# A change to a kernel

A Trainium2 kernel in Tile for eight cores. Each change is traced through the code before it is run; then its result is given, and at the end why.

## The inputs

From the reference program:

~~~python
D_MODEL = 1024
BATCH = 1
SEQ = 256
DEPTH = 2
N_A = DEPTH // 2
N_B = DEPTH - N_A
N_DENSE = (DEPTH + 1) // 2
N_MOE = DEPTH // 2
LA_HEADS = 8
LA_DK = 128
LA_DV = 128
QK_W = LA_HEADS * LA_DK
V_W = LA_HEADS * LA_DV
QKV_W = 2 * QK_W + V_W
A_PROJ_W = QKV_W + V_W + 2 * LA_HEADS
CONV_W = 4
CHUNK = 64
SW_HEADS = 16
SW_KV_HEADS = 4
SW_GROUP = SW_HEADS // SW_KV_HEADS
SW_HD = 64
Q_W = SW_HEADS * SW_HD
KV_W = SW_KV_HEADS * SW_HD
WINDOW = 128
BLOCK = 128
N_BUCKETS = 32
MAX_DIST = 128
D_FF = 3584
N_EXPERTS = 8
TOP_K = 2
EPS = 1e-6
NEG_INF = -1e30
kernel_name = "yoco_gdn_swa_sink_moe"
_drawn_inputs = setup_float32
def setup_float32(seed: int = 0) -> dict:
    key = jax.random.key(0)
    ks = iter(jax.random.split(key, 32))
    D = D_MODEL
    def nrm(shape, scale):
        return jax.random.normal(next(ks), shape, jnp.float32) * scale
    def gain(shape):
        return 1.0 + nrm(shape, 0.02)
    x = nrm((BATCH, SEQ, D), 1.0)
    a_norm = gain((N_A, D))
    a_w_in = nrm((N_A, D, A_PROJ_W), D ** -0.5)
    a_conv = nrm((N_A, CONV_W, QKV_W), CONV_W ** -0.5)
    a_log_decay = jnp.log(jax.random.uniform(next(ks), (N_A, LA_HEADS), jnp.float32, 1.0, 16.0))
    dt = jnp.exp(jax.random.uniform(next(ks), (N_A, LA_HEADS), jnp.float32,
                                    math.log(1e-3), math.log(1e-1)))
    a_dt_bias = dt + jnp.log(-jnp.expm1(-dt))
    a_out_norm = gain((N_A, LA_DV))
    a_w_out = nrm((N_A, V_W, D), V_W ** -0.5)
    kv_norm = gain((D,))
    kv_w = nrm((D, 2 * KV_W), D ** -0.5)
    k_norm = gain((SW_HD,))
    b_norm = gain((N_B, D))
    b_w_q = nrm((N_B, D, Q_W), D ** -0.5)
    q_norm = gain((N_B, SW_HD))
    b_sinks = nrm((N_B, SW_HEADS), 1.0)
    b_w_o = nrm((N_B, Q_W, D), Q_W ** -0.5)
    rel_bias = nrm((N_BUCKETS, SW_HEADS), 0.5)
    ffn_norm = gain((DEPTH, D))
    dense_w_gate = nrm((N_DENSE, D, D_FF), D ** -0.5)
    dense_w_up = nrm((N_DENSE, D, D_FF), D ** -0.5)
    dense_w_down = nrm((N_DENSE, D_FF, D), D_FF ** -0.5)
    moe_router = nrm((N_MOE, D, N_EXPERTS), D ** -0.5)
    moe_w_gate = nrm((N_MOE, N_EXPERTS, D, D_FF), D ** -0.5)
    moe_w_up = nrm((N_MOE, N_EXPERTS, D, D_FF), D ** -0.5)
    moe_w_down = nrm((N_MOE, N_EXPERTS, D_FF, D), D_FF ** -0.5)
    return {"x": x, "a_norm": a_norm, "a_w_in": a_w_in, "a_conv": a_conv,
            "a_log_decay": a_log_decay, "a_dt_bias": a_dt_bias, "a_out_norm": a_out_norm,
            "a_w_out": a_w_out, "kv_norm": kv_norm, "kv_w": kv_w, "k_norm": k_norm,
            "b_norm": b_norm, "b_w_q": b_w_q, "q_norm": q_norm, "b_sinks": b_sinks,
            "b_w_o": b_w_o, "rel_bias": rel_bias, "ffn_norm": ffn_norm,
            "dense_w_gate": dense_w_gate, "dense_w_up": dense_w_up, "dense_w_down": dense_w_down,
            "moe_router": moe_router, "moe_w_gate": moe_w_gate, "moe_w_up": moe_w_up,
            "moe_w_down": moe_w_down}
def setup_float32(seed=0):
    import zlib
    import numpy as np
    out = dict(_drawn_inputs(seed))
    spreads = {}
    factors = {'k_norm': 4.7, 'b_norm': 5.383, 'q_norm': 8.0, 'b_sinks': 22.081}
    for name, (base, spread) in spreads.items():
        noise = np.random.default_rng([zlib.crc32(name.encode()), seed]).standard_normal(out[name].shape)
        drawn = base * np.exp(spread * noise) if base else spread * noise
        out[name] = __import__('jax').numpy.asarray(drawn.astype(out[name].dtype))
    for name, factor in factors.items():
        out[name] = (out[name] * factor).astype(out[name].dtype)
    return out
def setup_inputs():
    return {k: jnp.asarray(v).astype(jnp.bfloat16) for k, v in setup_float32(0).items()}
~~~

## The kernel

This version passes the check below. Parts that the changes do not touch are left out, as marked.

~~~python
import numpy as np
import concourse.bass as bass
from concourse import mybir
BF = mybir.dt.bfloat16
F16 = mybir.dt.float16
F32 = mybir.dt.float32
I32 = mybir.dt.int32
A = mybir.ActivationFunctionType
OP = mybir.AluOpType
AX = mybir.AxisListType
P = 128
G8 = [list(range(8))]
EPS = 1e-6
def input_shard_spec():
    a = ("core_a", "core_b", "hbm")
    return {
        "moe_w_gate": (None, a, None, None),
        "moe_w_up": (None, a, None, None),
        "moe_w_down": (None, a, None, None),
        "dense_w_gate": (None, None, a),
        "dense_w_up": (None, None, a),
        "dense_w_down": (None, a, None),
# ... lines 23 to 25 left out
    }
def _t5_bucket(dist):
    n = np.maximum(dist, 0)
    safe = np.maximum(n, 1).astype(np.float32)
    large = 16 + (np.log(safe / 16) / np.log(128 / 16) * 16).astype(np.int32)
    large = np.minimum(large, 31)
    return np.where(n < 16, n, large).astype(np.int32)
def _consts():
    i = np.arange(P)
    ident = np.eye(P)
    lev = []
    for l in range(7):
        b = 1 << l
        s, c = i[:, None], i[None, :]
        m = ((c // b) % 2 == 1) & ((s // b) == (c // b) - 1)
        lev.append(m.astype(np.float64))
    tri_strict = (i[:, None] < i[None, :]).astype(np.float64)
    blk = (i[:, None] // 64 == i[None, :] // 64).astype(np.float64)
    c16 = np.concatenate([ident] + lev + [tri_strict, blk], axis=1).astype(np.float16)
    tri_le = (i[:, None] <= i[None, :]).astype(np.float64)
    iota = np.broadcast_to(np.arange(256)[None, :], (P, 256))
    c32 = np.concatenate([ident, tri_le, tri_strict, tri_le * (P ** -0.5), iota], axis=1).astype(np.float32)
    x = np.arange(383) - 127
    dist = 128 - x
# ... lines 50 to 53 left out
    neg = np.where(ok, 0.0, -1e30)[None, :].astype(np.float32)
    return c16, c32, oh[:32].astype(np.float16), neg
def kernel(tc, ins, outs):
    nc = tc.nc
# ... lines 58 to 62 left out
    neg_d = nc.inline_tensor(neg_np, name="negtab")
    pid = nc.partition_id()
    from contextlib import ExitStack
    es = ExitStack()
    with es:
        cp = es.enter_context(tc.sbuf_pool(name="const", bufs=1))
        gp = es.enter_context(tc.sbuf_pool(name="gu", bufs=4))
        pp = es.enter_context(tc.psum_pool(name="ps", bufs=8))
        dr = es.enter_context(tc.tile_pool(name="dr", bufs=1, space=bass.MemoryType.DRAM))
        def ps(name, shape=(P, 512), dt=F32):
            return pp.tile(list(shape), dt, tag="ps", name=name)
        def gate_on(dma, on):
            tc.add_manual_dep(
                dma.ins, on.ins.name,
                mybir.DependencyInfo(mybir.DependencyClass.Sync, mybir.DependencyReason.DATA),
                reason="window")
        nc.scalar.preload_act_table_set("natural_log_exp_and_others")
        wA = es.enter_context(tc.sbuf_pool(name="watt", bufs=1))
        pools = []
        def phase(name, side="right"):
            p = tc.sbuf_pool(name=name, bufs=1, reuse_waits="tile", side=side)
            pools.append(p)
            return p.__enter__()
        def end_phase():
            pools.pop().__exit__(None, None, None)
        wD = phase("dense")
        sp = phase("gdn", "left")
        x = sp.tile([P, 2, 1024], BF, name="x")
        for T in range(2):
            nc.sync.dma_start(out=x[:, T, :], in_=ins["x"][0][T * P:(T + 1) * P, :])
        c16 = cp.tile([P, c16_np.shape[1]], F16, name="c16")
        c32 = cp.tile([P, c32_np.shape[1]], F32, name="c32")
        nc.sync.dma_start(out=c16[:], in_=c16_d[:, :])
        rows = sp.tile([64, P], BF, name="rows")
        nc.vector.memset(rows[:], 0.0)
        win = ins["a_w_in"][0]
        wqkv = sp.tile([P, 8, 3, P], BF, name="wqkv")
# ... lines 100 to 103 left out
        wzba = sp.tile([P, 8, 130], BF, name="wzba")
# ... lines 105 to 117 left out
        bc = sp.tile([P, 4], BF, name="bc")
        nc.gpsimd.dma_start(out=bc[:, 0:1], in_=ins["a_log_decay"][0:1, bass.ds(pid, 1)].partition_broadcast(P))
        nc.gpsimd.dma_start(out=bc[:, 1:2], in_=ins["a_dt_bias"][0:1, bass.ds(pid, 1)].partition_broadcast(P))
        nc.gpsimd.dma_start(out=bc[:, 2:4], in_=ins["b_sinks"][0:1, bass.ds(pid * 2, 2)].partition_broadcast(P))
        rb = sp.tile([32, 2], BF, name="rb")
        nc.gpsimd.dma_start(out=rb[:], in_=ins["rel_bias"][:, bass.ds(pid * 2, 2)])
        xo = sp.tile([32, 1024], BF, name="xo")
        nc.sync.dma_start(out=xo[:], in_=ins["x"][0][bass.ds(pid * 32, 32), :])
        wout = sp.tile([P, 1024], BF, name="wout")
        nc.sync.dma_start(out=wout[:], in_=ins["a_w_out"][0])
        oh = sp.tile([32, 383], F16, name="oh")
        nc.sync.dma_start(out=oh[:], in_=oh_d[:, :])
        neg = sp.tile([P, 383], F32, name="neg")
        nc.sync.dma_start(out=neg[:], in_=neg_d[0:1, :].partition_broadcast(P))
        dgu = wD.tile([P, 8, 2, 448], BF, name="dgu")
        nc.sync.dma_start(out=dgu[:, :, 0, :], in_=ins["dense_w_gate"][0].rearrange("(k p) f -> p k f", p=P))
        nc.sync.dma_start(out=dgu[:, :, 1, :], in_=ins["dense_w_up"][0].rearrange("(k p) f -> p k f", p=P))
        ddn = wD.tile([112, 4, 1024], BF, name="ddn")
        nc.sync.dma_start(out=ddn[:], in_=ins["dense_w_down"][0].rearrange("(k p) f -> p k f", p=112))
        wq = sp.tile([P, 8, P], BF, name="wq")
        nc.sync.dma_start(out=wq[:], in_=ins["b_w_q"][0].rearrange("(k p) f -> p k f", p=P))
        wkk = sp.tile([P, 8, P], BF, name="wkk")
        wv = sp.tile([P, 8, 64], BF, name="wv")
# ... lines 141 to 146 left out
        wo = wA.tile([P, 1024], BF, name="wo")
        nc.sync.dma_start(out=wo[:], in_=ins["b_w_o"][0])
        wr = wA.tile([P, 8, 8], BF, name="wr")
        nc.sync.dma_start(out=wr[:], in_=ins["moe_router"][0].rearrange("(k p) e -> p k e", p=P))
        gu_dmas, gu = [], []
        dn_dmas = []
        def load_gu(i):
            t = gp.tile([P, 2, 8, 512], BF, tag="gu", name=f"gu{i}")
            gu.append(t)
            r = []
            for j, nm in enumerate(("moe_w_gate", "moe_w_up")):
                r.append(nc.sync.dma_start(
                    out=t[:, j], in_=ins[nm][0, 0][:, i * 512:(i + 1) * 512].rearrange("(k p) f -> p k f", p=P)))
            return r
        def load_dn(h, q):
            return nc.sync.dma_start(
                out=dn[h][:, q * 7:(q + 1) * 7, :],
                in_=ins["moe_w_down"][0, 0][q * 896:(q + 1) * 896, h * 512:(h + 1) * 512].rearrange("(k p) f -> p k f", p=P))
        ident = c16[:, 0:128]
        def levT(l):
            return c16[:, 128 * (1 + l):128 * (2 + l)]
        trist16 = c16[:, 128 * 8:128 * 9]
        blk16 = c16[:, 128 * 9:128 * 10]
        id32 = c32[:, 0:128]
        trile32 = c32[:, 128:256]
        mstrict = c32[:, 256:384]
        minclS = c32[:, 384:512]
        iota = c32[:, 512:768]
        onesb = cp.tile([P, P], BF, name="onesb")
        nc.vector.memset(onesb[:], 1.0)
        ones16 = cp.tile([P, P], F16, name="ones16")
        nc.vector.memset(ones16[:], 1.0)
        epsc = cp.tile([P, 1], F32, name="epsc")
        nc.vector.memset(epsc[:], EPS)
        onec = cp.tile([P, 1], F32, name="onec")
        nc.vector.memset(onec[:], 1.0)
        lnsc = cp.tile([P, 1], F32, name="lnsc")
        nc.vector.memset(lnsc[:], float(np.log(P ** -0.5)))
        identb = cp.tile([P, P], BF, name="identb")
        nc.vector.tensor_copy(identb[:], ident)
        def bcast(ap, shape):
            return ap.to_broadcast(shape)
        prow = ps("prow", (P, 64), BF)
        nc.tensor.transpose(prow[:], rows[:], identb[0:64, 0:64])
        cols = cp.tile([P, 64], F32, name="cols")
        nc.vector.tensor_copy(cols[:], prow[:])
        ss = sp.tile([P, 2], F32, name="ss")
        rs = sp.tile([P, 2], F32, name="rs")
        sqj = sp.tile([P, 1024], BF, name="sqj")
        xs = sp.tile([P, 2, 1024], F16, name="xs")
        for T in range(2):
            nc.scalar.activation(sqj[:], x[:, T, :], A.Square, accum_out=ss[:, T:T + 1])
        nc.scalar.activation(rs[:], ss[:], A.Ln, bias=epsc[:], scale=1.0 / 1024)
        nc.scalar.activation(rs[:], rs[:], A.Exp, scale=-0.5)
        for T in range(2):
            nc.vector.tensor_scalar(xs[:, T, :], x[:, T, :], rs[:, T:T + 1], None, op0=OP.mult)
        xnT = sp.tile([P, 8, 256], F16, name="xnT")
        for k2 in range(4):
            pt = ps("pt", (P, 512), F16)
            for kk in range(2):
                for T in range(2):
                    k = k2 * 2 + kk
                    nc.tensor.transpose(pt[:, kk * 256 + T * 128:kk * 256 + T * 128 + 128],
                                        xs[:, T, k * 128:(k + 1) * 128], ident)
            for kk in range(2):
                k = k2 * 2 + kk
                if kk == 0:
                    nc.vector.tensor_scalar(xnT[:, k, :], pt[:, 0:256], cols[:, k:k + 1], None, op0=OP.mult)
                else:
                    nc.scalar.activation(xnT[:, k, :], pt[:, 256:512], A.Copy, scale=cols[:, k:k + 1])
        dcw = sp.tile([P, 3, 4, P], F16, name="dcw")
        for j in range(3):
            for t in range(4):
                nc.gpsimd.tensor_scalar(dcw[:, j, t, :], ident, cols[:, 40 + 4 * j + t:41 + 4 * j + t], None, op0=OP.mult)
        qkvp = sp.tile([P, 3, 260], F16, name="qkvp")
        nc.vector.memset(qkvp[:, :, 0:4], 0.0)
        qkvs = sp.tile([P, 3, 256], F32, name="qkvs")
        for j in range(3):
            pj = ps("pj", (P, 256))
            for k in range(8):
                nc.tensor.matmul(pj[:], wqkv[:, k, j, :], xnT[:, k, :], start=(k == 0), stop=(k == 7))
            nc.scalar.copy(qkvp[:, j, 4:260], pj[:])
            pc = ps("pc", (P, 256))
            for t in range(4):
                nc.tensor.matmul(pc[:], dcw[:, j, t, :], qkvp[:, j, 1 + t:257 + t], start=(t == 0), stop=(t == 3))
            e = sp.tile([P, 256], F32, name="esil", bufs=2)
            nc.scalar.activation(e[:], pc[:], A.Exp, scale=-1.0)
            nc.gpsimd.tensor_scalar(e[:], e[:], 1.0, None, op0=OP.add)
            nc.vector.reciprocal(e[:], e[:])
            nc.vector.tensor_tensor(qkvs[:, j, :], pc[:], e[:], op=OP.mult)
        zt = sp.tile([P, 2, P], F32, name="zt")
        ba = sp.tile([P, 2, 2], F32, name="ba")
        for T in range(2):
# ... lines 240 to 243 left out
            ez = sp.tile([P, P], F32, name="ez", bufs=2)
            nc.scalar.activation(ez[:], pz[:, 0:128], A.Exp, scale=-1.0)
            nc.gpsimd.tensor_scalar(ez[:], ez[:], 1.0, None, op0=OP.add)
            nc.vector.reciprocal(ez[:], ez[:])
            nc.vector.tensor_tensor(zt[:, T, :], pz[:, 0:128], ez[:], op=OP.mult)
        scal = cp.tile([P, 8], F32, name="scal")
        nc.vector.tensor_copy(scal[:, 0:4], bc[:])
        nc.scalar.activation(scal[:, 4:5], scal[:, 0:1], A.Exp)
        beta = sp.tile([P, 2], F32, name="beta")
# ... lines 253 to 255 left out
        u = sp.tile([P, 2], F32, name="u")
        nc.vector.tensor_scalar(u[:], ba[:, 1, :], scal[:, 1:2], None, op0=OP.add)
        ua = sp.tile([P, 2], F32, name="ua")
        nc.scalar.activation(ua[:], u[:], A.Abs)
        nc.scalar.activation(ua[:], ua[:], A.Exp, scale=-1.0)
        nc.scalar.activation(ua[:], ua[:], A.Ln, bias=onec[:])
        nc.vector.scalar_tensor_tensor(u[:], u[:], 0.0, ua[:], op0=OP.max, op1=OP.add)
        g = sp.tile([P, 2], F32, name="g")
        nc.vector.tensor_scalar(g[:], u[:], scal[:, 4:5], -1.0, op0=OP.mult, op1=OP.mult)
        gB = sp.tile([P, 2, P], F32, name="gB")
        bB = sp.tile([P, 2, P], F32, name="bB")
        nc.gpsimd.tensor_copy(gB[:], bcast(g[:].unsqueeze(2), [P, 2, P]))
        nc.gpsimd.tensor_copy(bB[:], bcast(beta[:].unsqueeze(2), [P, 2, P]))
        pG = ps("pG")
        for c in range(2):
            nc.tensor.matmul(pG[:, c * 128:(c + 1) * 128], gB[:, c, :], trile32, start=True, stop=True)
            nc.tensor.matmul(pG[:, 256 + c * 128:384 + c * 128], bB[:, c, :], id32, start=True, stop=True)
        pGc = ps("pGc", (P, 2))
        nc.tensor.matmul(pGc[:], trile32, g[:], start=True, stop=True)
        Gc = sp.tile([P, 2], F32, name="Gc")
        nc.vector.tensor_copy(Gc[:], pGc[:])
        GR = sp.tile([P, 4, P], F32, name="GR")
        nc.vector.tensor_copy(GR[:], pG[:].rearrange("p (a b) -> p a b", a=4))
        D = sp.tile([P, 2, P], F32, name="D")
# ... lines 280 to 282 left out
        DA = sp.tile([P, 2, P], F32, name="DA")
        nc.gpsimd.tensor_tensor(DA[:], D[:], bcast(mstrict.unsqueeze(1), [P, 2, P]), op=OP.mult)
        nc.gpsimd.tensor_tensor(DA[:], DA[:], GR[:, 2:4, :], op=OP.mult)
        DI = sp.tile([P, 2, P], F32, name="DI")
        nc.gpsimd.tensor_tensor(DI[:], D[:], bcast(minclS.unsqueeze(1), [P, 2, P]), op=OP.mult)
        eG1 = sp.tile([P, 2, P], F32, name="eG1")
# ... lines 289 to 291 left out
        ktl = sp.tile([P, 1], F32, name="ktl")
        nc.scalar.activation(ktl[:], Gc[:, 0:1], A.Exp, scale=-1.0, bias=GR[:, 0, 127:128])
        gl1 = None
        sqb = sp.tile([P, 2, 256], BF, name="sqb")
# ... lines 296 to 298 left out
        rqk = sp.tile([P, 2, 256], F32, name="rqk")
        nc.scalar.activation(rqk[:].rearrange("p a b -> p (a b)"), pss[:], A.Ln, bias=epsc[:])
        nc.scalar.activation(rqk[:], rqk[:], A.Exp, scale=-0.5)
        qkn = sp.tile([P, 2, 256], F16, name="qkn")
        nc.vector.tensor_tensor(qkn[:], qkvs[:, 0:2, :], rqk[:], op=OP.mult)
        v16 = sp.tile([P, 256], F16, name="v16")
# ... lines 305 to 307 left out
        AT = sp.tile([P, 2, P], F16, name="AT")
        aT = sp.tile([P, 2, P], F16, name="aT")
# ... lines 310 to 317 left out
        BT = sp.tile([P, 2, 7, P], F16, name="BT")
# ... lines 319 to 325 left out
        ktail = sp.tile([P, P], F16, name="ktail")
        nc.vector.tensor_scalar(ktail[:], ptk[:, 0:128], ktl[:], None, op0=OP.mult)
        vb = sp.tile([P, 2, P], F16, name="vb")
        for c in range(2):
            nc.scalar.activation(vb[:, c, :], ptk[:, 128 + c * 128:256 + c * 128], A.Copy, scale=beta[:, c:c + 1])
        kbeg = sp.tile([P, P], F16, name="kbeg")
        nc.gpsimd.tensor_tensor(kbeg[:], kT[:, 128:256], eG1[:, 0, :], op=OP.mult)
        qe = sp.tile([P, P], F16, name="qe")
        nc.gpsimd.tensor_tensor(qe[:], qT[:, 128:256], eG1[:, 1, :], op=OP.mult)
        XX = sp.tile([P, 2, 2, P], F16, name="XX")
# ... lines 336 to 340 left out
        Y = sp.tile([P, 2, P], F16, name="Y")
        for l in range(1, 7):
            for c in range(2):
                py = ps("py", (P, 128))
# ... lines 345 to 354 left out
        vn = sp.tile([P, 2, P], F16, name="vn")
# ... lines 356 to 360 left out
        st = sp.tile([P, P], F16, name="st")
# ... lines 362 to 364 left out
        r1 = sp.tile([P, P], F16, name="r1")
# ... lines 366 to 373 left out
        so = sp.tile([P, 2], F32, name="so")
        osq = sp.tile([P, P], F32, name="osq")
        oz = sp.tile([P, 2, P], F16, name="oz")
# ... lines 377 to 386 left out
        oT = sp.tile([P, 256], F16, name="oT")
        nc.vector.tensor_scalar(oT[:], pot[:], cols[:, 52:53], None, op0=OP.mult)
        hT = cp.tile([P, 8, 32], F32, name="hT")
        pxo = ps("pxo", (P, 256), BF)
        for k in range(8):
            nc.tensor.transpose(pxo[:, k * 32:(k + 1) * 32], xo[:, k * 128:(k + 1) * 128], identb[0:32, 0:32])
        nc.vector.tensor_copy(hT[:], pxo[:].rearrange("p (k t) -> p k t", k=8))
        rbB = sp.tile([32, 2, P], F16, name="rbB")
        nc.vector.tensor_copy(rbB[:], bcast(rb[:].unsqueeze(2), [32, 2, P]))
        TB = cp.tile([P, 2, 256], F32, name="TB")
        for h in range(2):
            pb = ps("pb", (P, 383))
            nc.tensor.matmul(pb[:], rbB[:, h, :], oh[:], start=True, stop=True)
            fb = sp.tile([P, 383], F32, name="fb", bufs=2)
            nc.vector.tensor_tensor(fb[:], pb[:], neg[:], op=OP.add)
            db = dr.tile([P, 383], F32, name=f"db{h}")
# ... lines 403 to 405 left out
        wqf = wA.tile([P, 8, P], F16, name="wqf")
        nc.gpsimd.tensor_tensor(wqf[:], wq[:], bcast(cols[:, 32:40].unsqueeze(2), [P, 8, P]), op=OP.mult)
        wkf = wA.tile([P, 8, P], F16, name="wkf")
        nc.gpsimd.tensor_tensor(wkf[:], wkk[:], bcast(cols[:, 24:32].unsqueeze(2), [P, 8, P]), op=OP.mult)
        wvf = wA.tile([P, 8, 64], F16, name="wvf")
        nc.gpsimd.tensor_tensor(wvf[:], wv[:], bcast(cols[:, 24:32].unsqueeze(2), [P, 8, 64]), op=OP.mult)
        gq = cp.tile([P, 1], F32, name="gq")
        nc.vector.tensor_scalar(gq[:], cols[:, 53:54], 0.125, None, op0=OP.mult)
        wr32 = cp.tile([P, 8, 8], F32, name="wr32")
        nc.gpsimd.tensor_tensor(wr32[:], wr[:], bcast(cols[:, 16:24].unsqueeze(2), [P, 8, 8]), op=OP.mult)
        def exchange_sum(parts, nm):
            src = cp.tile([P, 8, 8, 32], F16, name="xsrc")
            dst = cp.tile([P, 8, 256], F16, tag="xdst", name="xdst_" + nm)
            for k in range(8):
                p = parts(k)
                pv = p.rearrange("p (s t) -> p s t", s=8)
                if k % 2 == 0:
                    nc.vector.tensor_copy(src[:, :, k, :], pv)
                else:
                    nc.scalar.copy(src[:, :, k, :], pv)
            with tc.collective(replica_groups=G8, shared_outs=[dst[:]], sems=1) as cc:
                inc = cc.remote_dma_broadcast_einops(
                    dst[:], src[:].rearrange("p s k t -> p s (k t)"), remote_sem=cc.sems[0],
                    rearrange="R p S f -> S p R f")
                cc.wait_inc(cc.sems[0], inc, acquire=[dst[:]])
            pe = ps("pe", (P, 256))
            for r in range(8):
                nc.tensor.matmul(pe[:], ident, dst[:, r, :], start=(r == 0), stop=(r == 7))
            return nc.vector.tensor_tensor(hT[:], hT[:], pe[:].rearrange("p (k t) -> p k t", k=8), op=OP.add)
        def rstd_own(nm):
            sq = cp.tile([P, 8, 32], BF, name="sqo")
            nc.vector.tensor_tensor(sq[:], hT[:], hT[:], op=OP.mult)
            pq = ps("pq", (P, 32))
            for k in range(8):
                nc.tensor.matmul(pq[:], onesb[:], sq[:, k, :], start=(k == 0), stop=(k == 7))
            r = cp.tile([P, 32], F32, name="rso")
            nc.scalar.activation(r[:], pq[:], A.Ln, bias=epsc[:], scale=1.0 / 1024)
            nc.scalar.activation(r[:], r[:], A.Exp, scale=-0.5)
            return r
        def allgather(dst, src, pat, sizes=None):
            with tc.collective(replica_groups=G8, shared_outs=[dst], sems=1) as cc:
                inc = cc.remote_dma_broadcast_einops(dst, src, remote_sem=cc.sems[0], repeat=pat, sizes=sizes)
                cc.wait_inc(cc.sems[0], inc, acquire=[dst])
        def silu_mul(out, pg, pu, nm):
            nc.scalar.activation(out, pg, A.Silu)
            return nc.vector.tensor_tensor(out, out, pu, op=OP.mult)
        def parts1(k):
            p = ps("pw", (P, 256))
            nc.tensor.matmul(p[:], wout[:, k * 128:(k + 1) * 128], oT[:], start=True, stop=True)
            return p[:]
        exchange_sum(parts1, "a")
        end_phase()
        dp = phase("dn", "left")
        dnp = pools.pop()
        dn = [dp.tile([P, 28, 512], BF, name=f"dn{h}") for h in range(2)]
        sp = phase("ffn")
        r = rstd_own("f0")
        hg = cp.tile([P, 8, 32], F32, name="hg")
        nc.gpsimd.tensor_tensor(hg[:], hT[:], bcast(cols[:, 8:16].unsqueeze(2), [P, 8, 32]), op=OP.mult)
        hn = cp.tile([P, 8, 32], F16, name="hn")
        nc.vector.tensor_tensor(hn[:], hg[:], bcast(r[:].unsqueeze(1), [P, 8, 32]), op=OP.mult)
        hnA = cp.tile([P, 8, 8, 32], F16, name="hnA", tag="hnA")
        allgather(hnA[:].rearrange("p r k t -> p r (k t)"), hn[:].rearrange("p k t -> p (k t)"), "R p f -> S p R f")
        actT = sp.tile([112, 4, 256], F16, name="actT")
        for f in range(4):
            pgu = ps("pgu", (112, 512))
            for j in range(2):
                for k in range(8):
                    nc.tensor.matmul(pgu[:, j * 256:(j + 1) * 256], dgu[:, k, j, f * 112:(f + 1) * 112],
                                     hnA[:, :, k, :], start=(k == 0), stop=(k == 7))
            sg = sp.tile([112, 256], F32, name="sg", bufs=2)
            nc.scalar.activation(sg[:], pgu[:, 0:256], A.Silu)
            nc.vector.tensor_tensor(actT[:, f, :], sg[:], pgu[:, 256:512], op=OP.mult)
        def parts2(k):
            p = ps("pd", (P, 256))
            for f in range(4):
                nc.tensor.matmul(p[:], ddn[:, f, k * 128:(k + 1) * 128], actT[:, f, :], start=(f == 0), stop=(f == 3))
            return p[:]
        exchange_sum(parts2, "b")
        end_phase()
        end_phase()
        sp = phase("att")
        r = rstd_own("at")
        hr = sp.tile([P, 8, 32], F16, name="hr")
        nc.vector.tensor_tensor(hr[:], hT[:], bcast(r[:].unsqueeze(1), [P, 8, 32]), op=OP.mult)
        hrA = cp.tile([P, 8, 8, 32], F16, name="hrA", tag="hnA")
        allgather(hrA[:].rearrange("p r k t -> p r (k t)"), hr[:].rearrange("p k t -> p (k t)"), "R p f -> S p R f")
        pqk = ps("pqk")
        for j, w in enumerate((wqf, wkf)):
            for k in range(8):
                nc.tensor.matmul(pqk[:, j * 256:(j + 1) * 256], w[:, k, :], hrA[:, :, k, :], start=(k == 0), stop=(k == 7))
        sq2 = sp.tile([P, 512], BF, name="sq2")
        nc.scalar.activation(sq2[:], pqk[:], A.Square)
        pn = ps("pn")
        blkb = cp.tile([P, P], BF, name="blkb")
        nc.vector.tensor_copy(blkb[:], blk16)
        nc.tensor.matmul(pn[:], blkb[:], sq2[:], start=True, stop=True)
        rn = sp.tile([P, 512], F32, name="rn")
        nc.scalar.activation(rn[:], pn[:], A.Ln, bias=epsc[:], scale=1.0 / 64)
        nc.scalar.activation(rn[:], rn[:], A.Exp, scale=-0.5)
        qk = sp.tile([P, 512], F16, name="qk")
        nc.vector.scalar_tensor_tensor(qk[:, 0:256], pqk[:, 0:256], gq[:], rn[:, 0:256], op0=OP.mult, op1=OP.mult)
        nc.vector.scalar_tensor_tensor(qk[:, 256:512], pqk[:, 256:512], cols[:, 54:55], rn[:, 256:512], op0=OP.mult, op1=OP.mult)
        vt = sp.tile([P, 2, 64], F16, name="vt")
        pvv = ps("pvv", (64, 256))
        for k in range(8):
            nc.tensor.matmul(pvv[:], wvf[:, k, :], hrA[:, :, k, :], start=(k == 0), stop=(k == 7))
        vT = sp.tile([64, 256], F16, name="vT")
        nc.scalar.copy(vT[:], pvv[:])
        pvt = ps("pvt", (P, 128), F16)
        for T in range(2):
            nc.tensor.transpose(pvt[:, T * 64:(T + 1) * 64], vT[:, T * 128:(T + 1) * 128], ident[0:64, 0:64])
        nc.scalar.copy(vt[:], pvt[:].rearrange("p (a b) -> p a b", a=2))
        sc = sp.tile([P, 2, 384], F32, name="sc")
        mx = sp.tile([P, 2, 2], F32, name="mx")
        for h in range(2):
            pS = ps("pS", (P, 384))
            hs = slice(h * 64, (h + 1) * 64)
            nc.tensor.matmul(pS[:, 0:256], qk[hs, 128:256], qk[hs, 256:512], start=True, stop=True)
            nc.tensor.matmul(pS[:, 256:384], qk[hs, 0:128], qk[hs, 256:384], start=True, stop=True)
            nc.vector.tensor_tensor(sc[:, h, 0:256], pS[:, 0:256], TB[:, h, :], op=OP.add)
            nc.vector.tensor_tensor(sc[:, h, 256:384], pS[:, 256:384], TB[:, h, 128:256], op=OP.add)
            nc.vector.reduce_max(mx[:, h, 0:1], sc[:, h, 0:256], axis=AX.X)
            nc.vector.reduce_max(mx[:, h, 1:2], sc[:, h, 256:384], axis=AX.X)
            nc.vector.tensor_scalar(mx[:, h, :], mx[:, h, :], scal[:, 2 + h:3 + h], None, op0=OP.max)
        nm = sp.tile([P, 2, 2], F32, name="nm")
        nc.vector.tensor_scalar(nm[:], mx[:], -1.0, None, op0=OP.mult)
        den = sp.tile([P, 2, 2], F32, name="den")
        es_ = sp.tile([P, 2, 2], F32, name="es_")
        pr_ = sp.tile([P, 2, 384], F32, name="pr_")
        for h in range(2):
            nc.scalar.activation(pr_[:, h, 0:256], sc[:, h, 0:256], A.Exp, bias=nm[:, h, 0:1], accum_out=den[:, h, 0:1])
            nc.scalar.activation(pr_[:, h, 256:384], sc[:, h, 256:384], A.Exp, bias=nm[:, h, 1:2], accum_out=den[:, h, 1:2])
            nc.scalar.activation(es_[:, h, :], nm[:, h, :], A.Exp, bias=scal[:, 2 + h:3 + h])
        nc.vector.tensor_tensor(den[:], den[:], es_[:], op=OP.add)
        nc.vector.reciprocal(den[:], den[:])
        pb16 = sp.tile([P, 2, 384], F16, name="pb16")
        PT = sp.tile([P, 2, 3, P], F16, name="PT")
        pO = ps("pO", (P, 256))
        for h in range(2):
# ... lines 546 to 548 left out
            for j in range(3):
                nc.tensor.transpose(pT[:, j * 128:(j + 1) * 128], pb16[:, h, j * 128:(j + 1) * 128], ident)
            nc.scalar.copy(PT[:, h], pT[:].rearrange("p (a b) -> p a b", a=3))
            hs = slice(h * 64, (h + 1) * 64)
            nc.tensor.matmul(pO[hs, 0:128], vt[:, 0, :], PT[:, h, 2, :], start=True, stop=True)
            nc.tensor.matmul(pO[hs, 128:256], vt[:, 0, :], PT[:, h, 0, :], start=True, stop=False)
            nc.tensor.matmul(pO[hs, 128:256], vt[:, 1, :], PT[:, h, 1, :], start=False, stop=True)
        OT = sp.tile([P, 256], F16, name="OT")
        nc.vector.tensor_copy(OT[:], pO[:])
        def parts3(k):
            p = ps("pw3", (P, 256))
            nc.tensor.matmul(p[:], wo[:, k * 128:(k + 1) * 128], OT[:], start=True, stop=True)
            return p[:]
        exchange_sum(parts3, "c")
        end_phase()
        sp = phase("moe")
        r = rstd_own("mo")
        hf = sp.tile([P, 8, 32], F32, name="hf")
# ... lines 567 to 570 left out
        hm = sp.tile([P, 8, 32], F16, name="hm")
        nc.vector.tensor_tensor(hm[:], hf[:], bcast(cols[:, 16:24].unsqueeze(2), [P, 8, 32]), op=OP.mult)
        lg = sp.tile([32, 8], F32, name="lg")
        nc.vector.tensor_copy(lg[:], plg[:])
        top = sp.tile([32, 8], F32, name="top")
        nc.vector.max(top[:], lg[:])
        gt = sp.tile([32, 8], F32, name="gt")
        ntop = sp.tile([32, 4], F32, name="ntop")
# ... lines 579 to 584 left out
        xtok = sp.tile([32, 1032], F16, name="xtok")
        nc.vector.scalar_tensor_tensor(xtok[:, 1024:1032], lg[:], top[:, 1:2], gt[:], op0=OP.is_ge, op1=OP.mult)
        pxt = ps("pxt", (32, 1024), F16)
        for k in range(8):
            nc.tensor.transpose(pxt[:, k * 128:(k + 1) * 128], hm[:, k, :], ident)
        nc.vector.tensor_copy(xtok[:, 0:1024], pxt[:])
        X = cp.tile([P, 2, 1032], F16, name="X", tag="X")
        allgather(X[:], xtok[:], "R (T t) c -> S (R t) T c", {"T": 2, "t": 16})
        m16 = sp.tile([P, 2], F16, name="m16")
        gcol = sp.tile([P, 2], F32, name="gcol")
        nc.vector.tensor_copy(gcol[:], X[:, :, bass.ds(pid + 1024, 1)].rearrange("p a b -> p (a b)"))
        nc.vector.tensor_scalar(m16[:], gcol[:], 0.0, None, op0=OP.is_gt)
        ppos = ps("ppos", (P, 4))
        nc.tensor.matmul(ppos[:, 0:1], trist16, m16[:, 0:1], start=True, stop=True)
        nc.tensor.matmul(ppos[:, 1:2], trist16, m16[:, 1:2], start=True, stop=False)
        nc.tensor.matmul(ppos[:, 1:2], ones16[:], m16[:, 0:1], start=False, stop=True)
        pos = sp.tile([P, 2], F32, name="pos")
        nc.vector.tensor_copy(pos[:], ppos[:, 0:2])
        m32 = sp.tile([P, 2], F32, name="m32")
        nc.vector.tensor_scalar(m32[:], gcol[:], 0.0, None, op0=OP.is_gt)
        N = 256
        Sel = sp.tile([P, 2, 256], F16, name="Sel")
        SelG = sp.tile([P, 2, 256], F16, name="SelG")
        for T in range(2):
            nc.vector.tensor_scalar(Sel[:, T, :], iota, pos[:, T:T + 1], m32[:, T:T + 1], op0=OP.is_equal, op1=OP.mult)
            nc.vector.tensor_scalar(SelG[:, T, :], iota, pos[:, T:T + 1], gcol[:, T:T + 1], op0=OP.is_equal, op1=OP.mult)
        XgT = sp.tile([P, 8, 256], F16, name="XgT")
        for k in range(8):
            pgx = ps("pgx", (P, 256))
            for T in range(2):
                nc.tensor.matmul(pgx[:], X[:, T, k * 128:(k + 1) * 128], Sel[:, T, :], start=(T == 0), stop=(T == 1))
            if k % 2:
                nc.vector.tensor_copy(XgT[:, k, :], pgx[:])
            else:
                nc.scalar.copy(XgT[:, k, :], pgx[:])
        SGT = sp.tile([P, 2, 256], F16, name="SGT")
        for s in range(2):
            psg = ps("psg", (P, 256), F16)
            for T in range(2):
                nc.tensor.transpose(psg[:, T * 128:(T + 1) * 128], SelG[:, T, s * 128:(s + 1) * 128], ident)
            nc.scalar.copy(SGT[:, s, :].rearrange("p (r T t) -> p T r t", T=2, t=16),
                           psg[:].rearrange("p (T r t) -> p T r t", T=2, t=16))
        aM = sp.tile([P, 28, 256], F16, name="aM")
        for i in range(7):
            load_gu(i)
            if i == 3:
                for h in range(2):
                    for q in range(4):
                        load_dn(h, q)
            for ff in range(4):
                f = i * 4 + ff
                pg = ps("pg")
                for j in range(2):
                    for k in range(8):
                        nc.tensor.matmul(pg[:, j * 256:j * 256 + N], gu[i][:, j, k, ff * 128:(ff + 1) * 128],
                                         XgT[:, k, :N], start=(k == 0), stop=(k == 7))
                sm = sp.tile([P, 256], F32, name="sm", bufs=2)
                nc.scalar.activation(sm[:, :N], pg[:, 0:N], A.Silu)
                nc.vector.tensor_tensor(aM[:, f, :N], sm[:, :N], pg[:, 256:256 + N], op=OP.mult)
        YT = sp.tile([P, 8, 256], F16, name="YT")
        for d in range(8):
            py_ = ps("py_", (P, 256))
            for f in range(28):
                nc.tensor.matmul(py_[:, :N], dn[d // 4][:, f, (d % 4) * 128:(d % 4 + 1) * 128], aM[:, f, :N],
                                 start=(f == 0), stop=(f == 27))
            if d % 2:
                nc.vector.tensor_copy(YT[:, d, :N], py_[:, :N])
            else:
                nc.scalar.copy(YT[:, d, :N], py_[:, :N])
        Yt = sp.tile([P, 2, 1024], F16, name="Yt")
        for s in range(2):
            pyt = ps("pyt", (P, 1024), F16)
            for d in range(8):
                nc.tensor.transpose(pyt[:, d * 128:(d + 1) * 128], YT[:, d, s * 128:(s + 1) * 128], ident)
            if s:
                nc.vector.tensor_copy(Yt[:, s, :], pyt[:])
            else:
                nc.scalar.copy(Yt[:, s, :], pyt[:])
        def parts4(k):
            p = ps("pf", (P, 256))
            for s in range(2):
                nc.tensor.matmul(p[:], Yt[:, s, k * 128:(k + 1) * 128], SGT[:, s, :], start=(s == 0), stop=(s == 1))
            return p[:]
        exchange_sum(parts4, "d")
        ob = sp.tile([32, 1024], BF, name="ob")
        for hh in range(2):
            pfo = ps("pfo", (32, 512))
            for k in range(4):
                nc.tensor.transpose(pfo[:, k * 128:(k + 1) * 128], hT[:, hh * 4 + k, :], id32)
            if hh:
                nc.vector.tensor_copy(ob[:, 512:1024], pfo[:])
            else:
                nc.scalar.copy(ob[:, 0:512], pfo[:])
        OA = cp.tile([P, 2, 1024], BF, name="OA", tag="X")
        allgather(OA[:], ob[:], "R (T t) c -> S (R t) T c", {"T": 2, "t": 16})
        ov = outs[0][0].rearrange("(r T t) c -> T r t c", T=2, t=16)
        for T in range(2):
# ... lines 682 to 685 left out
~~~

## The check

Each version is built for the chip and then run in the instruction-level simulator with its race detector on. The run must end, and the outputs must be finite and agree with the reference within bounds. A version can fail by a data race, a semaphore race, a deadlock, NaN or inf, wrong values, a read of memory that it has not written, or a refusal by the build. The simulator fills memory that was never written with NaN and refuses most reads of bytes that still belong to an earlier tile. Tile gives a tile its slot at its first write; tiles of one tag take their slots in the order in which the code first writes them, while other ready work may be reordered; a deadlock over slots is found when the kernel is built.

## Change 1, to the kernel above

~~~diff
--- before.py
+++ after.py
@@ -66,7 +66,7 @@
     es = ExitStack()
     with es:
         cp = es.enter_context(tc.sbuf_pool(name="const", bufs=1))
-        gp = es.enter_context(tc.sbuf_pool(name="gu", bufs=4))
+        gp = es.enter_context(tc.sbuf_pool(name="gu", bufs=5))
         pp = es.enter_context(tc.psum_pool(name="ps", bufs=8))
         dr = es.enter_context(tc.tile_pool(name="dr", bufs=1, space=bass.MemoryType.DRAM))
         def ps(name, shape=(P, 512), dt=F32):
@@ -150,18 +150,25 @@
         nc.sync.dma_start(out=wr[:], in_=ins["moe_router"][0].rearrange("(k p) e -> p k e", p=P))
         gu_dmas, gu = [], []
         dn_dmas = []
-        def load_gu(i):
+        def load_gu(i, on=None):
             t = gp.tile([P, 2, 8, 512], BF, tag="gu", name=f"gu{i}")
             gu.append(t)
             r = []
             for j, nm in enumerate(("moe_w_gate", "moe_w_up")):
                 r.append(nc.sync.dma_start(
                     out=t[:, j], in_=ins[nm][0, 0][:, i * 512:(i + 1) * 512].rearrange("(k p) f -> p k f", p=P)))
+                if on is not None:
+                    gate_on(r[-1], on)
             return r
-        def load_dn(h, q):
-            return nc.sync.dma_start(
+        def load_dn(h, q, on=None):
+            d = nc.sync.dma_start(
                 out=dn[h][:, q * 7:(q + 1) * 7, :],
                 in_=ins["moe_w_down"][0, 0][q * 896:(q + 1) * 896, h * 512:(h + 1) * 512].rearrange("(k p) f -> p k f", p=P))
+            if on is not None:
+                gate_on(d, on)
+            return d
+        for i in range(3):
+            load_gu(i)
         ident = c16[:, 0:128]
         def levT(l):
             return c16[:, 128 * (1 + l):128 * (2 + l)]
@@ -471,8 +478,10 @@
             pgu = ps("pgu", (112, 512))
             for j in range(2):
                 for k in range(8):
-                    nc.tensor.matmul(pgu[:, j * 256:(j + 1) * 256], dgu[:, k, j, f * 112:(f + 1) * 112],
-                                     hnA[:, :, k, :], start=(k == 0), stop=(k == 7))
+                    mm = nc.tensor.matmul(pgu[:, j * 256:(j + 1) * 256], dgu[:, k, j, f * 112:(f + 1) * 112],
+                                          hnA[:, :, k, :], start=(k == 0), stop=(k == 7))
+                    if f == 0 and j == 0 and k == 0:
+                        load_gu(3, mm)
             sg = sp.tile([112, 256], F32, name="sg", bufs=2)
             nc.scalar.activation(sg[:], pgu[:, 0:256], A.Silu)
             nc.vector.tensor_tensor(actT[:, f, :], sg[:], pgu[:, 256:512], op=OP.mult)
@@ -493,7 +502,13 @@
         pqk = ps("pqk")
         for j, w in enumerate((wqf, wkf)):
             for k in range(8):
-                nc.tensor.matmul(pqk[:, j * 256:(j + 1) * 256], w[:, k, :], hrA[:, :, k, :], start=(k == 0), stop=(k == 7))
+                mm = nc.tensor.matmul(pqk[:, j * 256:(j + 1) * 256], w[:, k, :], hrA[:, :, k, :], start=(k == 0), stop=(k == 7))
+                if j == 0 and k == 0:
+                    load_dn(0, 0, mm)
+                    load_dn(0, 1, mm)
+                    load_dn(0, 2, mm)
+                    load_dn(0, 3, mm)
+                    load_dn(1, 0, mm)
         sq2 = sp.tile([P, 512], BF, name="sq2")
         nc.scalar.activation(sq2[:], pqk[:], A.Square)
         pn = ps("pn")
@@ -589,6 +604,12 @@
             nc.tensor.transpose(pxt[:, k * 128:(k + 1) * 128], hm[:, k, :], ident)
         nc.vector.tensor_copy(xtok[:, 0:1024], pxt[:])
         X = cp.tile([P, 2, 1032], F16, name="X", tag="X")
+        YT = sp.tile([P, 8, 256], F16, name="YT")
+        nc.gpsimd.memset(YT[:], 0.0)
+        smb = []
+        for i in range(3):
+            smb.append(sp.tile([P, 2, 256], F32, name=f"smb{i}"))
+            nc.gpsimd.memset(smb[-1][:], 0.0)
         allgather(X[:], xtok[:], "R (T t) c -> S (R t) T c", {"T": 2, "t": 16})
         m16 = sp.tile([P, 2], F16, name="m16")
         gcol = sp.tile([P, 2], F32, name="gcol")
@@ -598,73 +619,93 @@
         nc.tensor.matmul(ppos[:, 0:1], trist16, m16[:, 0:1], start=True, stop=True)
         nc.tensor.matmul(ppos[:, 1:2], trist16, m16[:, 1:2], start=True, stop=False)
         nc.tensor.matmul(ppos[:, 1:2], ones16[:], m16[:, 0:1], start=False, stop=True)
+        nc.tensor.matmul(ppos[:, 2:3], ones16[:], m16[:, 0:1], start=True, stop=False)
+        mm = nc.tensor.matmul(ppos[:, 2:3], ones16[:], m16[:, 1:2], start=False, stop=True)
+        load_gu(4, mm)
+        for q in range(1, 4):
+            load_dn(1, q)
+        cnt = sp.tile([1, 1], I32, name="cnt")
+        nc.vector.tensor_scalar(cnt[:], ppos[0:1, 2:3], 1.0, None, op0=OP.max)
         pos = sp.tile([P, 2], F32, name="pos")
         nc.vector.tensor_copy(pos[:], ppos[:, 0:2])
         m32 = sp.tile([P, 2], F32, name="m32")
         nc.vector.tensor_scalar(m32[:], gcol[:], 0.0, None, op0=OP.is_gt)
-        N = 256
-        Sel = sp.tile([P, 2, 256], F16, name="Sel")
+        Sel = sp.tile([P, 2, 256], BF, name="Sel")
         SelG = sp.tile([P, 2, 256], F16, name="SelG")
         for T in range(2):
             nc.vector.tensor_scalar(Sel[:, T, :], iota, pos[:, T:T + 1], m32[:, T:T + 1], op0=OP.is_equal, op1=OP.mult)
-            nc.vector.tensor_scalar(SelG[:, T, :], iota, pos[:, T:T + 1], gcol[:, T:T + 1], op0=OP.is_equal, op1=OP.mult)
-        XgT = sp.tile([P, 8, 256], F16, name="XgT")
+        shp = {}
+        for en, eng in (("pe", nc.tensor), ("act", nc.scalar), ("dve", nc.vector)):
+            n = eng.value_load(cnt[0:1, 0:1], min_val=1, max_val=256)
+            sr = eng.shape_register(0)
+            eng.move_shape([sr], [[(1, n)]])
+            shp[en] = sr
+        Dp = lambda ap: ap.shape_from_register(shp["pe"])
+        Da = lambda ap: ap.shape_from_register(shp["act"])
+        Dv = lambda ap: ap.shape_from_register(shp["dve"])
+        XgT = sp.tile([P, 8, 256], BF, name="XgT")
         for k in range(8):
             pgx = ps("pgx", (P, 256))
             for T in range(2):
-                nc.tensor.matmul(pgx[:], X[:, T, k * 128:(k + 1) * 128], Sel[:, T, :], start=(T == 0), stop=(T == 1))
+                nc.tensor.matmul(Dp(pgx[:]), X[:, T, k * 128:(k + 1) * 128], Dp(Sel[:, T, :]), start=(T == 0), stop=(T == 1))
             if k % 2:
-                nc.vector.tensor_copy(XgT[:, k, :], pgx[:])
+                nc.vector.tensor_copy(Dv(XgT[:, k, :]), Dv(pgx[:]))
             else:
-                nc.scalar.copy(XgT[:, k, :], pgx[:])
+                nc.scalar.activation(Da(XgT[:, k, :]), Da(pgx[:]), A.Copy)
+        for T in range(2):
+            nc.vector.tensor_scalar(SelG[:, T, :], iota, pos[:, T:T + 1], gcol[:, T:T + 1], op0=OP.is_equal, op1=OP.mult)
         SGT = sp.tile([P, 2, 256], F16, name="SGT")
+        aM = sp.tile([P, 28, 256], BF, name="aM")
+        for i in range(7):
+            if i + 5 < 7:
+                pass
+            for ff in range(4):
+                f = i * 4 + ff
+                pg = ps("pg")
+                for j in range(2):
+                    for k in range(8):
+                        nc.tensor.matmul(Dp(pg[:, j * 256:(j + 1) * 256]), gu[i][:, j, k, ff * 128:(ff + 1) * 128],
+                                         Dp(XgT[:, k, :]), start=(k == 0), stop=(k == 7))
+                sm = smb[f % 3]
+                nc.scalar.activation(Da(sm[:, 0, :]), Da(pg[:, 0:256]), A.Silu)
+                nc.scalar.activation(Da(sm[:, 1, :]), Da(pg[:, 256:512]), A.Copy)
+                nc.vector.tensor_tensor(aM[:, f, :], sm[:, 0, :], sm[:, 1, :], op=OP.mult)
+            if i + 5 < 7:
+                load_gu(i + 5)
         for s in range(2):
             psg = ps("psg", (P, 256), F16)
             for T in range(2):
                 nc.tensor.transpose(psg[:, T * 128:(T + 1) * 128], SelG[:, T, s * 128:(s + 1) * 128], ident)
             nc.scalar.copy(SGT[:, s, :].rearrange("p (r T t) -> p T r t", T=2, t=16),
                            psg[:].rearrange("p (T r t) -> p T r t", T=2, t=16))
-        aM = sp.tile([P, 28, 256], F16, name="aM")
-        for i in range(7):
-            load_gu(i)
-            if i == 3:
-                for h in range(2):
-                    for q in range(4):
-                        load_dn(h, q)
-            for ff in range(4):
-                f = i * 4 + ff
-                pg = ps("pg")
-                for j in range(2):
-                    for k in range(8):
-                        nc.tensor.matmul(pg[:, j * 256:j * 256 + N], gu[i][:, j, k, ff * 128:(ff + 1) * 128],
-                                         XgT[:, k, :N], start=(k == 0), stop=(k == 7))
-                sm = sp.tile([P, 256], F32, name="sm", bufs=2)
-                nc.scalar.activation(sm[:, :N], pg[:, 0:N], A.Silu)
-                nc.vector.tensor_tensor(aM[:, f, :N], sm[:, :N], pg[:, 256:256 + N], op=OP.mult)
-        YT = sp.tile([P, 8, 256], F16, name="YT")
-        for d in range(8):
+        Yt = sp.tile([P, 8, 2, P], F16, name="Yt")
+        outp = {}
+        def down(d):
             py_ = ps("py_", (P, 256))
             for f in range(28):
-                nc.tensor.matmul(py_[:, :N], dn[d // 4][:, f, (d % 4) * 128:(d % 4 + 1) * 128], aM[:, f, :N],
+                nc.tensor.matmul(Dp(py_[:]), dn[d // 4][:, f, (d % 4) * 128:(d % 4 + 1) * 128], Dp(aM[:, f, :]),
                                  start=(f == 0), stop=(f == 27))
-            if d % 2:
-                nc.vector.tensor_copy(YT[:, d, :N], py_[:, :N])
-            else:
-                nc.scalar.copy(YT[:, d, :N], py_[:, :N])
-        Yt = sp.tile([P, 2, 1024], F16, name="Yt")
-        for s in range(2):
-            pyt = ps("pyt", (P, 1024), F16)
-            for d in range(8):
-                nc.tensor.transpose(pyt[:, d * 128:(d + 1) * 128], YT[:, d, s * 128:(s + 1) * 128], ident)
-            if s:
-                nc.vector.tensor_copy(Yt[:, s, :], pyt[:])
-            else:
-                nc.scalar.copy(Yt[:, s, :], pyt[:])
-        def parts4(k):
+            nc.scalar.activation(Da(YT[:, d, :]), Da(py_[:]), A.Copy)
+        def tr(d):
+            pyt = ps("pyt", (P, 256), F16)
+            for s in range(2):
+                nc.tensor.transpose(pyt[:, s * 128:(s + 1) * 128], YT[:, d, s * 128:(s + 1) * 128], ident)
+            nc.vector.tensor_copy(Yt[:, d].rearrange("p a b -> p (a b)"), pyt[:])
+        def comb(d):
             p = ps("pf", (P, 256))
             for s in range(2):
-                nc.tensor.matmul(p[:], Yt[:, s, k * 128:(k + 1) * 128], SGT[:, s, :], start=(s == 0), stop=(s == 1))
+                nc.tensor.matmul(p[:], Yt[:, d, s, :], SGT[:, s, :], start=(s == 0), stop=(s == 1))
             return p[:]
+        def parts4(d):
+            if d == 0:
+                down(0)
+                down(1)
+                tr(0)
+            if d + 2 < 8:
+                down(d + 2)
+            if d + 1 < 8:
+                tr(d + 1)
+            return comb(d)
         exchange_sum(parts4, "d")
         ob = sp.tile([32, 1024], BF, name="ob")
         for hh in range(2):
~~~

### Trace

1. Hunks in order.
 - Pool `gu` goes from 4 to 5 slots.
 - `load_gu` and `load_dn` gain an optional `on`, which calls `gate_on`. `load_gu(0..2)` are issued early.
 - The dense loop keeps `mm` and issues `load_gu(3, mm)`. The q/k loop issues five `load_dn` calls gated on its first matmul.
 - `YT` and `smb0..2` are created and zeroed on GpSimd before the token gather.
 - `ppos` column 2 becomes a count, copied to `cnt` (I32). `load_gu(4, mm)` and three `load_dn(1, q)` follow.
 - `Sel`, `XgT` and `aM` become BF. Shape registers on three engines cut the token dimension to n.
 - The expert loop, down projection, transpose and combine are rewritten. `Yt` becomes `[P, 8, 2, P]`. `SelG` and `SGT` move later.

2. Slots of `gu`. First writes come in the order 0, 1, 2 (early), 3 (dense), 4 (after the count), 5 and 6 (in the expert loop). Five slots take 0 to 4 with no wait. At i=0, `if i + 5 < 7: load_gu(i + 5)` stands after the four `ff` trips, so gu5 takes gu0's slot after its last matmul. At i=1, gu6 takes gu1's slot. At i=2, 7 < 7 is false. `gu[i]` is appended in order 0..6, so trip 6 reads `gu[6]`. Each index is loaded once and before its use.

3. Could those loads deadlock on the sync queue? gu5 waits for trip 0's matmuls, which need gu0, `XgT` and the PE shape register. None of these needs gu5 or anything behind it on that queue. gu3 waits for the first dense matmul, which needs `dgu` and `hnA`; `dgu` was queued earlier. gu4 waits for the count matmul, which needs gathered `X`. The later dn loads have no consumer before the down projection. No cycle appears.

4. Pieces of `dn`. Gated: (0,0), (0,1), (0,2), (0,3), (1,0). Ungated: `for q in range(1, 4): load_dn(1, q)`. That is 4 + 4, all of both tiles, 7 × 4 = 28 rows each. `dn` is made before the attention phase, so the name exists. The region was gdn's, and `reuse_waits="tile"` covers reuse. The first read is `down(0)`, well after.

5. Count and PSUM bits. Does column 2's `start=True` harm columns 0 and 1? The Trainium skill's PSUM page says first_mm clears bits over the bank and leaves data alone. Column 1's group has already stopped, so nothing is accumulated onto afterwards. Column 2 sums `m16` over both T with a ones matrix, so row 0 holds the number of chosen tokens, 0 to 256. `op0=OP.max` with 1.0 keeps n in 1..256, matching `min_val=1, max_val=256`. `ppos[:, 0:2]` is still what `pos` reads.

6. Do positions lie below n? `trist16` gives a strict prefix count and column 1 adds all of T=0, so chosen tokens have positions 0..n-1. `Sel` columns from n up are zero, and dropping them loses nothing. With no chosen token, n=1 and column 0 of `Sel` is zero, a finite case.

7. Shortened writes and NaN. `XgT`: DVE and ACT write n columns through `Dv` and `Da`; the only reader is `Dp(XgT[:, k, :])`, also n. `pgx` is written n and read n. `pg`: each half is written n and read n by the two activations. `sm`: ACT writes n columns of each half, but `tensor_tensor(aM[:, f, :], sm[:, 0, :], sm[:, 1, :])` reads all 256. Columns n..255 come from `nc.gpsimd.memset(smb[-1][:], 0.0)`, and n never changes, so the product there is 0. That line closes it for f = 0, 1, 2; f = 3 reuses buffer 0 with the same n, and f = 27 uses buffer 0.

8. `YT`: `down(d)` writes n columns; `tr(d)` transposes all 256. `nc.gpsimd.memset(YT[:], 0.0)` covers the tail. Without it `tr(d)` would transpose a tail that nothing has written in `YT`. `Yt[:, d]` is written whole. Rows of `SGT` from n up are zero and meet zeros.

9. Races. Tile tracks `smb` accesses: ACT on f=3 overwrites buffer 0 after DVE's f=0 multiply. The memsets are GpSimd on SBUF, which is legal. `pg` is read twice by ACT, with no DVE reader. The tile has a bank to itself, and j=0 ends before j=1 starts, so the second clearing of bits is harmless.

10. Order in `parts4`. d=0: down 0, down 1, tr 0, down 2, tr 1, comb 0. d=5: down 7, tr 6, comb 5. d=6: tr 7, comb 6. d=7: comb 7. Every `tr(d)` follows `down(d)` and every `comb(d)` follows `tr(d)`. At most a few of the eight PSUM slots are live, and each is released by an evacuation that needs no later slot. `py_`, `pyt` and `pf` fit one 2 KiB bank each.

11. Operands and values. `X` is F16 against BF `Sel`; both are 16-bit, and `Sel` holds exact 0 and 1. `XgT` and `aM` in BF lose bits, about 2^-9 relative per element, averaged over 1024 and 3584 terms; the weights are BF too. Routing and gates use `lg` and F16 `gcol`, which are untouched. `SelG` remains F16 for the transpose with F16 `ident`. `SGT` uses the same permutation as before and is read first in `comb(0)`.

12. Shape registers. Each of PE, ACT and DVE loads `cnt` itself, and each `D` helper is used only on its engine. All wrapped views end in one run of 256 elements, which matches one `(1, n)` entry. How the builder lowers `move_shape` is not printed.

13. Space, in bytes per partition, visible tiles. const is about 28,992, watt 7,296, gu 5 × 16,384 = 81,920, dn 57,344: 175,552. moe adds about 41,850 (aM 14,336, smb 6,144, YT, XgT and Yt 4,096 each, the rest smaller), giving about 217,400. The gdn phase is about 140,736 + 73,000 = 213,700. The SBUF page gives 229,376 active and about 212,992 after a 16 KiB descriptor scratch. Both totals lie inside the active size but slightly above the figure with the full scratch. The scratch size in this build is not printed, so refusal remains open.

14. Weighing. Slots, gates, prefix counts and orders close. The riskiest new accesses are the full-width reads of `sm` and `YT` behind shortened writes, closed by the two memsets. Step 13 is the one doubt: a refusal for space if the full scratch is reserved. The lookahead of 5 agrees consistently with the slots and loads. A pass is expected with moderate confidence; a build refusal is the alternative.

Verdict before the run: it passes the check (chance of passing: 62 in 100).

### Result

The version was refused by the build.

~~~text
ValueError: Not enough space for pool "gdn" with 71.1875 kb per partition, max_allocated=0 in MemoryType.SB. There was 70.40625 kb per partition left
Pool allocated at kernel.py:99
~~~

## Trying a fix

Step 13 found it: "gdn" needs 71.1875 KiB and 70.40625 is left, 800 bytes short, after `bufs=5` took 16 KiB. The same figures leave "moe" about 4.4 KiB short. Sharing slots between sequential gathers, and between `xtok` and `ob`, mends both and keeps five `gu` slots.

~~~diff
--- before.py
+++ after.py
@@ -604,5 +604,5 @@
             nc.tensor.transpose(pxt[:, k * 128:(k + 1) * 128], hm[:, k, :], ident)
         nc.vector.tensor_copy(xtok[:, 0:1024], pxt[:])
-        X = cp.tile([P, 2, 1032], F16, name="X", tag="X")
+        X = cp.tile([P, 2, 1032], F16, name="X", tag="hnA")
         YT = sp.tile([P, 8, 256], F16, name="YT")
         nc.gpsimd.memset(YT[:], 0.0)
@@ -708,5 +708,5 @@
             return comb(d)
         exchange_sum(parts4, "d")
-        ob = sp.tile([32, 1024], BF, name="ob")
+        ob = sp.tile([32, 1024], BF, name="ob", tag="xtok")
         for hh in range(2):
             pfo = ps("pfo", (32, 512))
@@ -717,5 +717,5 @@
             else:
                 nc.scalar.copy(ob[:, 0:512], pfo[:])
-        OA = cp.tile([P, 2, 1024], BF, name="OA", tag="X")
+        OA = cp.tile([P, 2, 1024], BF, name="OA", tag="hnA")
         allgather(OA[:], ob[:], "R (T t) c -> S (R t) T c", {"T": 2, "t": 16})
         ov = outs[0][0].rearrange("(r T t) c -> T r t c", T=2, t=16)
~~~

The const pool shrinks by 4,096 bytes, so "gdn" has about 74.4 KiB for 71.1875. Then "moe" needs about 39,744 of 41,376 bytes, if left-out lines hold no large tile. The shared slot passes through `hnA`, `hrA`, `X` and `OA` in order, each last read before the next gather, as two of them already did. Remaining risks are the BF values and the shape-register code, never yet run. Chance of passing: 76 in 100.

The patched version passed the check.

The run confirms that both sums now fit; no run had shown the `moe` shortage, whose size assumes no large tile in the left-out lines. The patch cures the fault for the check; the patched version was not run on a chip. It gives up separate slots, yet `X` already depended on the last reads of `hrA`, and `ob` on the gather of `xtok`. Moving `hg` and `hn` to `ffn` would have sufficed for `gdn` alone.

## Why change 1 failed

Pools that live together must fit in what the builder has. The Trainium skill's SBUF page gives that limit as about 208 KiB usable per partition, and the build enforces it when a pool is allocated. Before the change, four slots of `gu` left 86.40625 KiB at the same point, so the same `gdn` tiles fitted.

On a chip. The build refuses this version, so no program exists and nothing reaches a chip.

The trace in hindsight. Step 13 went wrong. It formed both totals, then set them aside with "The scratch size in this build is not printed, so refusal remains open". The SBUF page does print the 16 KiB reserve and about 208 KiB usable, so the sum itself decided for refusal. Step 14 then weighed this as a mere doubt and forecast a pass, though a shortage is certain on every schedule. Step 2 is true of the waits; the fifth slot's bytes were counted only in step 13. Step 11 calls `gcol` F16, but its tile is F32 and holds values copied from the F16 `X`; the outcome does not turn on it. The slots of step 2, the gates of step 4 and the memsets of steps 7 and 8 hold, and the patched version keeps them.

To carry over. When a change adds a slot or a tile to a pool, take each phase in which that pool lives and add up all its live pools in bytes against the 208 KiB or so that the SBUF page calls usable. Let a sum above it decide the forecast.
